# A change to a kernel

A Trainium2 kernel in raw Bass. Each change is traced through the code before it is run; then its result is given, and at the end why.

## The inputs

From the reference program:

~~~python
D_MODEL = 1024
BATCH = 1
SEQ = 4096
DEPTH = 1
CHUNK = 64
N_MIXERS = 4
HEAD_DIM = 64
W_MIX = D_MODEL
N_HEADS = W_MIX // HEAD_DIM
N_KV_HEADS = 4
KV_W = N_KV_HEADS * HEAD_DIM
SWA_WINDOW = 128
SWA_PREV_CHUNKS = SWA_WINDOW // CHUNK - 1
CHUNK_PREV = 8
REL_CLIP = 128
CONV_WIDTH = 3
N_MEM = 256
MEM_HEADS = 4
MEM_HEAD_DIM = 128
MEM_W = MEM_HEADS * MEM_HEAD_DIM
BRANCH_W = W_MIX + MEM_W
DECAY_LORA = 64
ICLR_LORA = 64
RWKV_HEADS = N_HEADS
RWKV_HEAD_DIM = HEAD_DIM
GN_EPS = 64e-5
NORM_EPS = 1e-6
NEG_INF = -1e30
P_A = 3 * W_MIX
P_B = W_MIX + 2 * KV_W
P_C = 3 * W_MIX
P_D = 3 * W_MIX + DECAY_LORA + ICLR_LORA
P_MIX = (P_A, P_B, P_C, P_D)
kernel_name = 'interleaved_chunk_causal_hybrid_trunk'
_drawn_inputs = setup_inputs
def setup_inputs(seed: int = 0) -> dict:
    key = jax.random.key(seed)
    ks = jax.random.split(key, 26)
    f32 = jnp.float32
    def nrm(k, shape, scale):
        return jax.random.normal(k, shape, f32) * scale
    n_a, n_b, n_c, n_d = _n_of(0), _n_of(1), _n_of(2), _n_of(3)
    extra = BRANCH_W + MEM_W
    return {
        'x': nrm(ks[0], (BATCH, SEQ, D_MODEL), 1.0),
        'mem': nrm(ks[1], (BATCH, N_MEM, D_MODEL), 1.0),
        'pre_norm': 1.0 + nrm(ks[2], (DEPTH, D_MODEL), 0.1),
        'post_norm': 1.0 + nrm(ks[3], (DEPTH, D_MODEL), 0.1),
        'mem_norm': 1.0 + nrm(ks[4], (DEPTH, D_MODEL), 0.1),
        'w_mem_kv': nrm(ks[5], (DEPTH, D_MODEL, 2 * MEM_W), D_MODEL ** -0.5),
        'w_out': nrm(ks[6], (DEPTH, BRANCH_W, D_MODEL), BRANCH_W ** -0.5),
        'w_in_a': nrm(ks[7], (n_a, D_MODEL, P_A + extra), D_MODEL ** -0.5),
        'conv_a': nrm(ks[8], (n_a, CONV_WIDTH, W_MIX), CONV_WIDTH ** -0.5),
        'w_in_b': nrm(ks[9], (n_b, D_MODEL, P_B + extra), D_MODEL ** -0.5),
        'sinks_b': nrm(ks[10], (n_b, N_HEADS), 1.0),
        'w_in_c': nrm(ks[11], (n_c, D_MODEL, P_C + extra), D_MODEL ** -0.5),
        'relbias_c': nrm(ks[12], (n_c, N_HEADS, 2 * REL_CLIP + 1), 0.5),
        'w_in_d': nrm(ks[13], (n_d, D_MODEL, P_D + extra), D_MODEL ** -0.5),
        'mu_d': jax.random.uniform(ks[14], (n_d, P_D), f32, 0.0, 1.0),
        'w0_d': jax.random.uniform(ks[15], (n_d, W_MIX), f32, -2.0, 4.0),
        'w2_d': nrm(ks[16], (n_d, DECAY_LORA, W_MIX), DECAY_LORA ** -0.5),
        'a0_d': nrm(ks[17], (n_d, W_MIX), 0.5),
        'a2_d': nrm(ks[18], (n_d, ICLR_LORA, W_MIX), ICLR_LORA ** -0.5),
        'kk_d': 0.85 + nrm(ks[19], (n_d, W_MIX), 0.1),
        'ka_d': 1.0 + nrm(ks[20], (n_d, W_MIX), 0.1),
        'rk_d': nrm(ks[21], (n_d, W_MIX), 0.1),
        'lnw_d': 1.0 + nrm(ks[22], (n_d, W_MIX), 0.1),
        'lnb_d': nrm(ks[23], (n_d, W_MIX), 0.02),
    }
def setup_inputs(seed=0):
    import zlib
    import numpy as np
    out = dict(_drawn_inputs(seed))
    spreads = {}
    factors = {'mem_norm': 7.083}
    for name, (base, spread) in spreads.items():
        noise = np.random.default_rng([zlib.crc32(name.encode()), seed]).standard_normal(out[name].shape)
        drawn = base * np.exp(spread * noise) if base else spread * noise
        out[name] = __import__('jax').numpy.asarray(drawn.astype(out[name].dtype))
    for name, factor in factors.items():
        out[name] = (out[name] * factor).astype(out[name].dtype)
    return out
~~~

## The kernel

This version passes the check below. Parts that the changes do not touch are left out, as marked.

~~~python
from contextlib import ExitStack
import concourse.bass as bass
from concourse import mybir
P = 128
D = 1024
SEQ = 4096
T = 512
NT = SEQ // T
SUB = T // P
KT = D // P
HK = KT // 2
CONV = 3
HALO = CONV - 1
MH = 4
HD = 128
NM = 256
MT = NM // P
BR = D + MH * HD
BT = BR // P
HALF = 512
EPS = 1e-6
SCALE = HD ** -0.5
MACROS = NT // 2
PAIRS = 20
# ... lines 25 to 33 stand in the diff
UNIT_OF = {}
KV_UNIT = {}
for _p in range(ALL_PAIRS):
# ... lines 37 to 47 left out
def count(kinds, p):
    return sum(KINDS[n % PAIRS] in kinds for n in range(p))
def trunk(nc, x, x_t, mem, in_gains, post_g, conv, w_in, w_kv, w_out, out):
# ... lines 51 to 55 left out
    with ExitStack() as ctx:
        base = -(-nc.sbuf_base // 64) * 64
        KB = 1024
        def at(name, offset, shape, dt=f32):
            return nc.alloc_sbuf_tensor_at(name, [P] + list(shape), dt, offset=base + offset)
        def sem(name):
            return ctx.enter_context(nc.semaphore(name))
# ... lines 63 to 85 stand in the diff
        ones = at("ones", C_AT, [P])
        ident = at("ident", C_AT + 512, [P])
# ... lines 88 to 90 left out
        eps = at("eps", C_AT + 1280, [1])
# ... lines 92 to 97 left out
        ysd = at("ysd", C_AT + 1504, [2])
# ... lines 99 to 117 left out
        pt_hi = at("pt_hi", X_AT + 20 * KB, [MT, T], f32r)
        pt_lo = at("pt_lo", X_AT + 24 * KB, [MT, T], f32r)
        mem_raw = at("mem_raw", Z_AT, [MH, T])
# ... lines 121 to 128 stand in the diff
        bank_a = [psum[:, 0, :], psum[:, 1, :]]
        bank_x = psum[:, 2, :]
        bank_b = psum[:, 3, :]
        token_sums = psum[:, 4, :]
# ... lines 133 to 138 left out
        q_kept = nc.dram_tensor("q_kept", [MACROS, MH, 2, P, T], f32, kind="Internal").ap()
        m_kept = nc.dram_tensor("m_kept", [MACROS, MH, 2, P, T], f32, kind="Internal").ap()
        g_kept = nc.dram_tensor("g_kept", [MACROS, KT, 2, P, T], f32, kind="Internal").ap()
        consts_set = sem("consts_set")
# ... lines 143 to 149 stand in the diff
        m_kept_dma = sem("m_kept_dma")
        g_kept_dma = sem("g_kept_dma")
        mem_dma = sem("mem_dma")
        kv_dma = sem("kv_dma")
        w_sum = sem("w_sum")
# ... lines 155 to 160 stand in the diff
        sd_done = sem("sd_done")
        rs_done = sem("rs_done")
        normed = sem("normed")
        t_made = sem("t_made")
        hop_hi_done = sem("hop_hi_done")
        hop_lo_done = sem("hop_lo_done")
# ... lines 167 to 169 left out
        c12_done = sem("c12_done")
        c22_done = sem("c22_done")
        c11_done = sem("c11_done")
        copied = sem("copied")
        silu_done = sem("silu_done")
        z_done = sem("z_done")
        halo_in = sem("halo_in")
        halo_out = sem("halo_out")
        tap2_done = sem("tap2_done")
        tap1_done = sem("tap1_done")
        tap0_done = sem("tap0_done")
        b_used = sem("b_used")
        gated = sem("gated")
# ... lines 183 to 220 left out
        block = ctx.enter_context(nc.Block())
        Y11, Y12 = x_in[:, 0, 0:HK, :], x_in[:, 1, 0:HK, :]
        Y21, Y22 = x_in[:, 0, HK:, :], x_in[:, 1, HK:, :]
        Y_OF = [Y11, Y12, Y12, Y22, Y11, Y21, Y21]
        def flat(ap):
# ... lines 226 to 246 stand in the diff
                             x_t[2 * m + tile][:, half * HK:(half + 1) * HK, :]).then_inc(x_dma[n], 16)
            def load_unit(u, kept):
                slot = u % SLOTS
                sp.wait_ge(unit_done, u - SLOTS + 1)
# ... lines 251 to 273 stand in the diff
                for i in range(PAIRS):
                    p = m * PAIRS + i
                    for r in range(PRODUCTS):
# ... lines 277 to 333 left out
        def _(pool):
# ... lines 335 to 343 left out
            def kept_as(kept, m, f):
                return kept[m, 2 * f:2 * f + 2].rearrange("f t p n -> p (f t) n")
            for p in range(ALL_PAIRS):
                m, i = divmod(p, PAIRS)
                kind = KINDS[i]
                if kind == "q":
                    pool.wait_ge(c12_done, p + 1)
# ... lines 351 to 363 stand in the diff
                if n >= 2:
                    pool.wait_ge(out_dma[n % 2], 16 * (n // 2))
                pool.dma_start(x_res[:, n % 2, :], x[n * P:(n + 1) * P, :]).then_inc(x_res_dma[n % 2], 16)
            pool.wait_ge(gated, 4 * 4 * MACROS)
            load_residual(0)
            load_residual(1)
            for n in range(NT * SUB):
                pool.wait_ge(y_final, 2 * n + 2)
                pool.dma_start(out[n * P:(n + 1) * P, :], x_res[:, n % 2, :]).then_inc(out_dma[n % 2], 16)
                if n + 2 < NT * SUB:
                    load_residual(n + 2)
            for n in range(2):
# ... lines 376 to 391 stand in the diff
                nc.scalar.activation(sums_of(tile)[:, 0:n], token_sums[:, 0:n], ACT.Sqrt, scale=1.0 / D,
                                     bias=eps[:]).then_inc(sd_done, 1)
            def build_hi(u, src):
                slot = u % SLOTS
                if u >= SLOTS:
                    act.wait_ge(unit_done, u - SLOTS + 1)
                    if u < UNITS0:
                        act.wait_ge(slot_kept[slot], 16 * (u // SLOTS))
                nc.scalar.activation(slots[:, slot, 0, :], src, ACT.Copy).then_inc(w_hi, 1)
# ... lines 401 to 407 stand in the diff
            def kv_hi(b, half):
                act.wait_ge(kv_dma, 16 * (b + 1))
                build_hi(KV_UNIT[b, half], raw_kv[:, half, :])
            def operand_hi(m, r):
# ... lines 412 to 424 stand in the diff
                    act.wait_ge(t_made, 4 * m + 4)
                nc.scalar.activation(hop_hi[:, r, :, :], Y_OF[r], ACT.Copy).then_inc(hop_hi_done, 1)
            def evacuate(p, r):
                m, i = divmod(p, PAIRS)
                kind, a = KINDS[i], bank_a[p % 2]
                if r in (R1, R5, R6, R4):
# ... lines 431 to 483 stand in the diff
                if b < MH:
                    if part == 0:
# ... lines 486 to 489 left out
                    nc.scalar.activation(v_t[:], kv_out, ACT.Copy).then_inc(v_copied, 1)
                else:
# ... lines 492 to 515 stand in the diff
                for r in range(PRODUCTS):
                    step = i * PRODUCTS + r
# ... lines 518 to 533 stand in the diff
                            k = step - 45
                            act.wait_ge(mem_dma, 16)
                            if k == 0:
# ... lines 537 to 543 stand in the diff
                        if step == 62:
                            act.wait_ge(normed, NT * KT + KT)
                            act.wait_ge(hop_lo_done, MACROS * PRODUCTS)
                            nc.scalar.activation(mem_hi[:], mem_in[:], ACT.Copy).then_inc(mem_hi_done, 1)
                    if p in KV_AFTER and r in (R5, R6):
# ... lines 549 to 559 stand in the diff
            def query(n):
# ... lines 561 to 633 left out
                    conv_split(step + 4)
# ... lines 635 to 643 stand in the diff
                dve.wait_ge(sd_done, tile + 1)
                dst = sums_of(tile)[:, 0:n]
                nc.vector.reciprocal(dst, dst).then_inc(rs_done, 1)
            def norm(tile, k):
                dve.wait_ge(rs_done, tile + 1)
                row = x_in[:, tile % 2, k, :]
                nc.vector.scalar_tensor_tensor(out=row, in0=row, scalar=gains[:, 0, k:k + 1], in1=sums_of(tile)[:],
# ... lines 651 to 660 stand in the diff
                    dve.wait_ge(t_made, 4 * m + 2)
                    dst, a, b = Y11, Y12, Y11
                else:
                    dve.wait_ge(hop_lo_done, m * PRODUCTS + R2 + 1)
                    dst, a, b = Y21, Y21, Y12
                nc.vector.tensor_tensor(dst, a, b, ALU.subtract).then_inc(t_made, 1)
            def operand_lo(m, r):
                dve.wait_ge(hop_hi_done, m * PRODUCTS + r + 1)
# ... lines 669 to 691 stand in the diff
                slot = u % SLOTS
                dve.wait_ge(w_hi, u + 1)
                nc.vector.tensor_tensor(slots[:, slot, 1, :], unit_source(p, r), slots[:, slot, 0, :].bitcast(f32),
                                        ALU.subtract).then_inc(w_lo, 1)
            def build(u):
                if u < UNITS0:
                    p, r = divmod(u + 1, PRODUCTS)
                    if r in (R5, R6, R3, R7) and u + 1 < UNITS0:
                        weight_sum(p, r)
                    unit_lo(u)
# ... lines 702 to 706 left out
            def keys_values(b):
                dve.wait_ge(kv_hi_done, b + 1)
                if b < MH:
                    nc.vector.tensor_tensor(k_lo[:, b, :], kv_out, k_hi[:, b, :].bitcast(f32),
                                            ALU.subtract).then_inc(kv_lo_done, 1)
                else:
# ... lines 713 to 784 stand in the diff
                elif r != R4:
                    dve.wait_ge({R3: c12_done, R7: c22_done, R2: c11_done}[r], p + 1)
                if kind == "u":
                    dst, done = zb[:, n, HALO:], z_done
                    if r == R4:
                        dve.wait_ge(copied, count("qc", p))
                else:
                    dst, done = mix[:, n, :], (b_used if kind == "b" else gated)
                    if kind == "b":
                        dve.wait_ge(tap0_done, 4 * group + n + 1)
                nc.vector.tensor_tensor(dst, src, dst, ALU.mult).then_inc(done, 1)
            def convolve(p, n):
                group = conv_group(p)
# ... lines 798 to 817 left out
                dst = mix[:, n, :]
                nc.vector.tensor_scalar(dst, z[:, 2:2 + T], w[:, 2:3], None, ALU.mult).then_inc(tap2_done, 1)
                dve.wait_ge(tap2_done, k + 1)
                nc.vector.scalar_tensor_tensor(out=dst, in0=z[:, 1:1 + T], scalar=w[:, 1:2], in1=dst,
                                               op0=ALU.mult, op1=ALU.add).then_inc(tap1_done, 1)
                dve.wait_ge(tap1_done, k + 1)
# ... lines 824 to 857 stand in the diff
            operand_lo(0, R4)
            for p in range(ALL_PAIRS):
                m, i = divmod(p, PAIRS)
                kind = KINDS[i]
                for r in range(PRODUCTS):
# ... lines 863 to 872 left out
                    if kind == "u" and r == R4:
                        convolve(p, 0)
                    if kind == "b" and r in (R1, R5, R6):
# ... lines 876 to 912 stand in the diff
                            inverse(NT, NM)
                        if 58 <= step < 62:
                            dve.wait_ge(rs_done, NT + 1)
# ... lines 916 to 920 left out
                        if step == 63:
                            dve.wait_ge(mem_hi_done, 1)
                            nc.vector.tensor_tensor(mem_lo[:], mem_in[:], mem_hi[:].bitcast(f32),
                                                    ALU.subtract).then_inc(mem_lo_done, 1)
                    if p in KV_AFTER and r in (R5, R6):
# ... lines 926 to 949 stand in the diff
                nc.vector.tensor_tensor(wo_lo[:, k, :], wo_raw[:, k % 4, :], wo_hi[:, k, :].bitcast(f32),
                                        ALU.subtract).then_inc(wo_lo_done, 1)
            def query(n):
                dve.wait_ge(q_hi_done, n + 1)
                nc.vector.tensor_tensor(q_lo[:], q_raw[:], q_hi[:].bitcast(f32), ALU.subtract).then_inc(q_lo_done, 1)
# ... lines 955 to 1043 left out
        def _(pe):
            def product(dst, left, right, first, last):
                (a, b), (c, d) = left, right
# ... lines 1047 to 1056 stand in the diff
                return slots[:, u % SLOTS, 0, :], slots[:, u % SLOTS, 1, :]
            def unit_ready(u):
                if u in BUILT:
                    pe.wait_ge(w_lo, BUILT[u] + 1)
# ... lines 1061 to 1110 left out
            def turn_values(b):
                pe.wait_ge(v_copied, b - MH + 1)
                if b > MH:
                    pe.wait_ge(kv_lo_done, b)
                for a in range(MT):
# ... lines 1116 to 1134 stand in the diff
                    if p - 1 in KV_AFTER and r == R5 and KV_AFTER.index(p - 1) >= MH:
                        turn_values(KV_AFTER.index(p - 1))
# ... lines 1137 to 1190 left out
def kernel(**inputs):
# ... lines 1192 to 1194 left out
    w_in = np.asarray(inputs["w_in_a"])[0]
    w_out = np.asarray(inputs["w_out"])[0]
    w_kv = np.asarray(inputs["w_mem_kv"])[0]
    b_col, c_col, u_col, gate_col, q_col = 0, D, 2 * D, 3 * D, 3 * D + BR
# ... lines 1199 to 1208 stand in the diff
        "mem": np.asarray(inputs["mem"])[0].reshape(NM, KT, P).transpose(2, 1, 0),
        "in_gains": np.stack([np.asarray(inputs[g])[0].reshape(KT, P).T for g in ("pre_norm", "mem_norm")], axis=1),
# ... lines 1211 to 1217 left out
    arrays, args = {}, []
    for name, a in ins.items():
        arrays[f"in_{name}"] = np.ascontiguousarray(a)
        args.append(nc.dram_tensor(f"in_{name}", list(a.shape), mybir.dt.from_np(a.dtype), kind="ExternalInput").ap())
# ... lines 1222 to 1225 left out
~~~

## The check

Each version is built for the chip and then run in the instruction-level simulator with its race detector on. The run must end, and the outputs must be finite and agree with the reference within bounds. A version can fail by a data race, a semaphore race, a deadlock, NaN or inf, wrong values, a read of memory that it has not written, or a refusal by the build. The simulator fills memory that was never written with NaN and refuses most reads of bytes that still belong to an earlier tile.

## Change 1, to the kernel above

~~~diff
--- before.py
+++ after.py
@@ -25,9 +25,11 @@
 PRODUCTS = 7
 ALL_PAIRS = MACROS * PAIRS
 UNITS0 = PAIRS * PRODUCTS
-KINDS = ["q", "q", "m", "m"] + ["c", "u", "b", "g"] * 4
+KINDS = ["m", "m"] + ["c", "u", "b", "g"] * 4 + ["q", "q"]
+FIRST_C, FIRST_Q = 2, 18
 R1, R5, R6, R3, R7, R2, R4 = range(PRODUCTS)
-SLOTS = 6
+SLOTS = 4
+CHUNKS = 6
 UNIT = 2 * HALF
 KV_BLOCKS = 2 * MH
 KV_AFTER = [3 * PAIRS + 10 + b for b in range(KV_BLOCKS)]
@@ -63,23 +65,22 @@
         hop_hi = at("hop_hi", 0, [PRODUCTS, HK, T], f32r)
         hop_lo = at("hop_lo", 56 * KB, [PRODUCTS, HK, T], f32r)
         slots = at("slots", 112 * KB, [SLOTS, 2, HALF], f32r)
-        X_AT = 136 * KB
+        raws = at("raws", 128 * KB, [CHUNKS, HALF])
+        X_AT = 140 * KB
         x_in = at("x_in", X_AT, [2, KT, T])
-        raw_b = at("raw_b", X_AT + 24 * KB, [4, HALF])
-        Z_AT = 168 * KB
+        Z_AT = 172 * KB
         zb = at("zb", Z_AT, [4, HALO + T])
         M_AT = Z_AT + 4 * (HALO + T) * 4
         mix = at("mix", M_AT, [4, T])
-        raw_a = at("raw_a", M_AT, [4, HALF])
         U_AT = M_AT + 8 * KB
         s1 = at("s1", U_AT, [T])
         p5 = at("p5", U_AT + 2 * KB, [T])
         u2 = at("u2", U_AT + 4 * KB, [T])
-        ut = at("ut", U_AT + 6 * KB, [2, T])
-        st = at("st", U_AT + 10 * KB, [T])
-        Q_AT = U_AT + 12 * KB
+        st = at("st", U_AT + 6 * KB, [T])
+        Q_AT = U_AT + 8 * KB
         sqt = at("sqt", Q_AT, [2, T])
         acc = at("acc", Q_AT + 4 * KB, [T])
+        first_sq = at("first_sq", 56 * KB, [2, KT, T])
         S_AT = Q_AT + 6 * KB
         st_w = at("st_w", S_AT, [2, HALF])
         C_AT = S_AT + 4 * KB
@@ -121,8 +122,8 @@
         conv_raw = at("conv_raw", Z_AT + 8 * KB, [KT, P])
         q_raw = at("q_raw", Z_AT + 12 * KB, [T])
         m_raw = at("m_raw", Z_AT + 14 * KB, [T])
-        probs = at("probs", Z_AT + 16 * KB, [SUB, NM])
-        x_res = at("x_res", Z_AT + 20 * KB, [2, D])
+        probs = at("probs", 136 * KB, [SUB, NM])
+        x_res = at("x_res", Z_AT + 16 * KB, [2, D])
         junk = at("junk", Q_AT + 4 * KB, [T])
         post_gain = at("post_gain", S_AT, [D])
         psum = ctx.enter_context(nc.psum_tensor("banks", [P, 8, HALF], f32))
@@ -143,7 +144,7 @@
         small_dma = sem("small_dma")
         post_dma = sem("post_dma")
         x_dma = [sem(f"x_dma{n}") for n in range(4)]
-        raw_dma = sem("raw_dma")
+        raw_dma = [sem(f"raw_dma{n}") for n in range(CHUNKS)]
         slot_dma = [sem(f"slot_dma{n}") for n in range(SLOTS)]
         slot_kept = [sem(f"slot_kept{n}") for n in range(SLOTS)]
         q_kept_dma = sem("q_kept_dma")
@@ -155,6 +156,7 @@
         w_hi = sem("w_hi")
         w_lo = sem("w_lo")
         unit_done = sem("unit_done")
+        first_sq_done = sem("first_sq_done")
         sq_done = sem("sq_done")
         acc_done = sem("acc_done")
         sums_done = sem("sums_done")
@@ -226,21 +228,59 @@
             return ap.rearrange("p a b -> p (a b)")
         def sums_of(tile):
             return st if tile == 1 else acc
-        def raw_of(p):
-            return raw_a if p < 2 else raw_b
+        X11, X21, X22, X12 = range(4)
+        def raw(p, x):
+            return raws[:, (4 * p + x) % CHUNKS, :]
+        def raw_landed(eng, p, x):
+            n = 4 * p + x
+            eng.wait_ge(raw_dma[n % CHUNKS], 16 * (n // CHUNKS + 1))
         def unit_source(p, r):
-            raw = raw_of(p)
-            return [raw[:, 0, :], st_w[:, 0, :], st_w[:, 1, :], st_w[:, 0, :], st_w[:, 1, :], raw[:, 1, :], raw[:, 3, :]][r]
+            return [raw(p, X11), st_w[:, 0, :], st_w[:, 1, :], st_w[:, 0, :], st_w[:, 1, :], raw(p, X12), raw(p, X22)][r]
+        TEMP = {R3: u2, R7: p5, R2: s1}
+        OF = {R3: 1, R7: 3, R2: 0, R4: 2}
+        ORDER = {R3: 1, R7: 2, R2: 3, R4: 4}
+        def temp_free(eng, p, r):
+            kind = KINDS[p % PAIRS]
+            if kind in "qc":
+                eng.wait_ge({R3: c12_done, R7: c22_done, R2: c11_done}[r], p + 1)
+            elif kind == "m":
+                eng.wait_ge(silu_done, 4 * count("mg", p) + ORDER[r])
+            else:
+                eng.wait_ge({"u": z_done, "b": b_used, "g": gated}[kind], 4 * conv_group(p) + ORDER[r])
         def sums_before(p, r):
             return 4 * p + min(r, 4)
         def conv_group(p):
-            return (p // PAIRS) * 4 + (p % PAIRS - 4) // 4
+            return (p // PAIRS) * 4 + (p % PAIRS - FIRST_C) // 4
+        def added_before(tile):
+            return (tile - 2) * (KT - 1)
+        def zb_free(eng, p):
+            m, i = divmod(p, PAIRS)
+            if KINDS[i] == "q":
+                if i > FIRST_Q:
+                    eng.wait_ge(q_kept_dma, 16 * (2 * m + 1))
+                else:
+                    eng.wait_ge(tap0_done, 4 * 4 * (m + 1))
+                    eng.wait_ge(halo_out, 2 * 4 * (m + 1))
+            elif i > FIRST_C:
+                eng.wait_ge(tap0_done, 4 * conv_group(p))
+                eng.wait_ge(halo_out, 2 * conv_group(p))
+            elif m:
+                eng.wait_ge(q_kept_dma, 16 * 2 * m)
+        def normed_for(m, block):
+            return 2 * KT * m + (("11", "12", "22", "21") if m == 0 else ("11", "21", "12", "22")).index(block) * HK + HK
         def prefetch_steps(m):
             return (45, 55, 58), (66, 76, 79)
         @block.sync
         def _(sp):
-            def load_raw(p):
-                sp.dma_start(flat(raw_of(p)), w_in[p]).then_inc(raw_dma, 16)
+            def load_raw(p, x):
+                n = 4 * p + x
+                if n >= CHUNKS:
+                    q, y = divmod(n - CHUNKS, 4)
+                    if y in (X11, X21):
+                        sp.wait_ge(w_sum, sums_before(q, R7))
+                    else:
+                        sp.wait_ge(w_lo, q * PRODUCTS + (R2 if y == X12 else R4) + 1)
+                sp.dma_start(raw(p, x), w_in[p, x]).then_inc(raw_dma[n % CHUNKS], 16)
             def load_x(n, m):
                 tile, half = n % 2, n // 2
                 sp.dma_start(x_in[:, tile, half * HK:(half + 1) * HK, :],
@@ -251,23 +291,27 @@
                 sp.dma_start(flat(slots[:, slot, :, :].bitcast(f32)), w_split[kept]).then_inc(slot_dma[slot], 16)
             load_x(0, 0)
             load_x(2, 0)
-            load_raw(0)
+            load_raw(0, X11)
             load_x(1, 0)
+            load_raw(0, X21)
+            load_raw(0, X22)
             load_x(3, 0)
+            load_raw(0, X12)
             for u in range(UNITS0):
                 p, r = divmod(u, PRODUCTS)
                 slot = u % SLOTS
                 sp.wait_ge(w_lo, u + 1)
                 sp.dma_start(w_split[u], flat(slots[:, slot, :, :].bitcast(f32))).then_inc(slot_kept[slot], 16)
-                if r == R4 and p + 1 < PAIRS:
-                    if p + 1 == 2:
-                        sp.wait_ge(hop_lo_done, R3 + 1)
-                    load_raw(p + 1)
+                if r == R1 and p + 1 < PAIRS:
+                    load_raw(p + 1, X11)
+                    load_raw(p + 1, X21)
+                if r == R3 and p + 1 < PAIRS:
+                    load_raw(p + 1, X22)
+                    load_raw(p + 1, X12)
                 if (p, r) == (3, R4):
                     sp.wait_ge(hop_lo_done, PRODUCTS)
-                    for n in range(3):
+                    for n in range(4):
                         load_x(n, 1)
-            load_x(3, 1)
             for n in range(SLOTS):
                 sp.wait_ge(slot_kept[n], 16 * len(range(n, UNITS0, SLOTS)))
             for m in range(1, MACROS):
@@ -351,13 +395,13 @@
                     pool.wait_ge(c22_done, p + 1)
                     pool.wait_ge(c11_done, p + 1)
                     pool.wait_ge(copied, count("qc", p) + 1)
-                    pool.dma_start(kept_as(q_kept, m, i), zb[:, :, HALO:]).then_inc(q_kept_dma, 16)
+                    pool.dma_start(kept_as(q_kept, m, i - FIRST_Q), zb[:, :, HALO:]).then_inc(q_kept_dma, 16)
                 if kind == "m":
                     pool.wait_ge(silu_done, 4 * (count("mg", p) + 1))
-                    pool.dma_start(kept_as(m_kept, m, i - 2), mix[:]).then_inc(m_kept_dma, 16)
+                    pool.dma_start(kept_as(m_kept, m, i), mix[:]).then_inc(m_kept_dma, 16)
                 if kind == "g":
                     pool.wait_ge(gated, 4 * (count("g", p) + 1))
-                    pool.dma_start(kept_as(g_kept, m, (i - 4) // 4), mix[:]).then_inc(g_kept_dma, 16)
+                    pool.dma_start(kept_as(g_kept, m, (i - FIRST_C) // 4), mix[:]).then_inc(g_kept_dma, 16)
             pool.wait_ge(w_lo, UNITS0)
             pool.dma_start(post_gain[:], post_g).then_inc(post_dma, 16)
             def load_residual(n):
@@ -376,16 +420,19 @@
                 pool.wait_ge(out_dma[n], 16 * NT * SUB // 2)
         @block.scalar
         def _(act):
+            def first_squares(tile, k):
+                act.wait_ge(x_dma[tile + 2 * (k // HK)], 16)
+                nc.scalar.activation(first_sq[:, tile, k:k + 2, :], x_in[:, tile, k:k + 2, :],
+                                     ACT.Square).then_inc(first_sq_done, 1)
             def square(tile, k):
-                src = x_in[:, tile % 2, k, :] if tile < NT else None
+                src = x_in[:, tile % 2, k, :]
                 act.wait_ge(x_dma[tile % 2 + 2 * (k // HK)], 16 * (tile // 2 + 1))
                 if k == 0:
-                    if tile > 1:
-                        act.wait_ge(normed, tile * KT)
+                    act.wait_ge(normed, tile * KT)
                     nc.scalar.activation(sums_of(tile)[:], src, ACT.Square).then_inc(sq_done, 1)
                 else:
-                    if tile * (KT - 1) + k > 2:
-                        act.wait_ge(acc_done, tile * (KT - 1) + k - 2)
+                    if added_before(tile) + k > 2:
+                        act.wait_ge(acc_done, added_before(tile) + k - 2)
                     nc.scalar.activation(sqt[:, k % 2, :], src, ACT.Square).then_inc(sq_done, 1)
             def root(tile, n=T):
                 act.wait_ge(sums_done, tile + 1)
@@ -401,7 +448,7 @@
             def unit_hi(u):
                 p, r = divmod(u, PRODUCTS)
                 if r in (R1, R2, R4):
-                    act.wait_ge(raw_dma, 16 * (p + 1))
+                    raw_landed(act, p, {R1: X11, R2: X12, R4: X22}[r])
                 else:
                     act.wait_ge(w_sum, sums_before(p, r))
                 build_hi(u, unit_source(p, r))
@@ -412,13 +459,15 @@
                 if m:
                     act.wait_ge(unit_done, UNIT_OF[m * PAIRS - 1, r] + 1)
                 if r == R1:
-                    act.wait_ge(normed, m * 2 * KT + HK)
+                    act.wait_ge(normed, normed_for(m, "11"))
                 elif r == R5:
                     act.wait_ge(t_made, 4 * m + 1)
                 elif r == R6:
                     act.wait_ge(t_made, 4 * m + 2)
                 elif r == R3:
-                    act.wait_ge(normed, (m + 1) * 2 * KT)
+                    act.wait_ge(normed, normed_for(m, "22"))
+                elif r == R2:
+                    act.wait_ge(normed, normed_for(m, "21"))
                 elif r == R7:
                     act.wait_ge(t_made, 4 * m + 3)
                 elif r == R4:
@@ -431,53 +480,34 @@
                     act.wait_ge(unit_done, UNIT_OF[p, r] + 1)
                 if r == R1:
                     if p:
-                        act.wait_ge(c11_done, p)
+                        temp_free(act, p - 1, R2)
                     nc.scalar.activation(s1[:], a, ACT.Copy).then_inc(s1_done, 1)
                 elif r == R5:
                     if p:
-                        act.wait_ge(c22_done, p)
+                        temp_free(act, p - 1, R7)
                     nc.scalar.activation(p5[:], bank_x, ACT.Copy).then_inc(p5_done, 1)
                 elif r == R6:
                     if p:
-                        act.wait_ge(c12_done, p)
+                        temp_free(act, p - 1, R3)
                     nc.scalar.activation(u2[:], a, ACT.Copy).then_inc(u2_done, 1)
                 elif r == R4 and kind in "qc":
-                    if kind == "c":
-                        act.wait_ge(q_kept_dma, 16 * 2 * (m + 1))
-                        if conv_group(p):
-                            act.wait_ge(tap0_done, 4 * conv_group(p))
-                            act.wait_ge(halo_out, 2 * conv_group(p))
-                    elif i:
-                        act.wait_ge(q_kept_dma, 16 * (2 * m + 1))
-                    elif m:
-                        act.wait_ge(tap0_done, 4 * 4 * m)
-                        act.wait_ge(halo_out, 2 * 4 * m)
+                    zb_free(act, p)
                     nc.scalar.activation(zb[:, 2, HALO:], a, ACT.Copy).then_inc(copied, 1)
                 if kind in "mg" and r in (R3, R7, R2, R4):
-                    n = 4 * count("mg", p)
                     if kind == "m":
                         if r == R3:
-                            if i == 2 and m:
+                            if i:
+                                act.wait_ge(m_kept_dma, 16 * (2 * m + 1))
+                            elif m:
                                 act.wait_ge(g_kept_dma, 16 * 4 * m)
-                            elif i == 2:
-                                act.wait_ge(w_lo, 2 * PRODUCTS)
-                            else:
-                                act.wait_ge(m_kept_dma, 16 * (2 * m + 1))
-                    if r == R3:
-                        act.wait_ge(c12_done, p + 1)
-                        dst, src = (ut if kind == "g" else mix)[:, 0 if kind == "g" else 1, :], ut[:, 0, :]
-                    elif r == R7:
-                        act.wait_ge(c22_done, p + 1)
-                        dst, src = (ut if kind == "g" else mix)[:, 1 if kind == "g" else 3, :], ut[:, 1, :]
-                    elif r == R2:
-                        act.wait_ge(c11_done, p + 1)
-                        dst, src = (ut if kind == "g" else mix)[:, 0, :], ut[:, 0, :]
-                    elif kind == "g":
-                        if conv_group(p):
+                    if r == R4:
+                        if kind == "g" and conv_group(p):
                             act.wait_ge(gated, 4 * conv_group(p))
-                        dst, src = st[:], a
+                        dst, src = (st[:] if kind == "g" else mix[:, OF[r], :]), a
                     else:
-                        dst, src = mix[:, 2, :], a
+                        act.wait_ge({R3: c12_done, R7: c22_done, R2: c11_done}[r], p + 1)
+                        src = TEMP[r][:]
+                        dst = src if kind == "g" else mix[:, OF[r], :]
                     nc.scalar.activation(dst, src, ACT.Silu).then_inc(silu_done, 1)
             def keys_values(b, part):
                 act.wait_ge(unit_done, KV_UNIT[b, 1] + 1)
@@ -492,24 +522,22 @@
                     act.wait_ge(v_turned_done, b - MH + 1)
                     nc.scalar.activation(v_hi[:, :, (b - MH) * HD:(b - MH + 1) * HD],
                                          v_turned.rearrange("p (a d) -> p a d", a=MT), ACT.Copy).then_inc(kv_hi_done, 1)
-            for k in range(KT):
-                square(0, k)
+            act.wait_ge(consts_set, 5)
+            nc.scalar.activation(ysd[:, 0:1], eps[:], ACT.Sqrt)
+            for k in range(0, KT, 2):
+                first_squares(0, k)
+            root(0)
             unit_hi(0)
-            act.wait_ge(consts_set, 5)
-            root(0)
-            for k in range(KT):
-                square(1, k)
+            for k in range(0, KT, 2):
+                first_squares(1, k)
+            root(1)
             operand_hi(0, R1)
             unit_hi(1)
-            root(1)
+            operand_hi(0, R5)
             unit_hi(2)
-            operand_hi(0, R5)
+            operand_hi(0, R6)
             unit_hi(3)
-            operand_hi(0, R6)
-            unit_hi(4)
-            operand_hi(0, R3)
-            unit_hi(5)
-            for r in (R7, R2, R4):
+            for r in (R3, R7, R2, R4):
                 operand_hi(0, r)
             for p in range(ALL_PAIRS):
                 m, i = divmod(p, PAIRS)
@@ -518,16 +546,14 @@
                     evacuate(p, r)
                     if m == 0 and step + SLOTS < UNITS0:
                         unit_hi(step + SLOTS)
-                    if m == 0 and step >= UNITS0 - HK:
-                        square(3, step - UNITS0 + KT)
-                    if m and m + 1 < MACROS and i == PAIRS - 1:
+                    if m + 1 < MACROS and i == PAIRS - 1:
                         operand_hi(m + 1, r)
                     if m + 1 < MACROS:
                         for half, (squares, sums, norms) in enumerate(prefetch_steps(m)):
                             tile = 2 * (m + 1) + half
-                            if 0 <= step - squares < (HK if m == 0 and half else KT):
+                            if 0 <= step - squares < KT:
                                 square(tile, step - squares)
-                            if step == sums + 1 and not (m == 0 and half):
+                            if step == sums + 1:
                                 root(tile)
                     else:
                         if 45 <= step < 45 + KT:
@@ -537,7 +563,7 @@
                                 act.wait_ge(normed, NT * KT)
                                 nc.scalar.activation(acc[:, 0:NM], mem_in[:, k, :], ACT.Square).then_inc(sq_done, 1)
                             else:
-                                act.wait_ge(acc_done, NT * (KT - 1) + k - 2)
+                                act.wait_ge(acc_done, added_before(NT) + k - 2)
                                 nc.scalar.activation(sqt[:, k % 2, 0:NM], mem_in[:, k, :], ACT.Square).then_inc(sq_done, 1)
                         if step == 56:
                             root(NT, NM)
@@ -549,11 +575,6 @@
                         kv_hi(KV_AFTER.index(p), r - R5)
                     if p - 1 in KV_AFTER and r in (R1, R6):
                         keys_values(KV_AFTER.index(p - 1), (r == R6) * 1)
-                if p == PAIRS - 1:
-                    operand_hi(1, R1)
-                    root(3)
-                    for r in (R5, R6, R3, R7, R2, R4):
-                        operand_hi(1, r)
             def wo_split(k):
                 act.wait_ge(wo_dma[k % 4], 16 * (k // 4 + 1))
                 nc.scalar.activation(wo_hi[:, k, :], wo_raw[:, k % 4, :], ACT.Copy).then_inc(wo_hi_done, 1)
@@ -635,9 +656,9 @@
         @block.vector
         def _(dve):
             def add_square(tile, k, n=T):
-                dve.wait_ge(sq_done, tile * KT + k + 1)
+                dve.wait_ge(sq_done, (tile - 2) * KT + k + 1)
                 if k > 1:
-                    dve.wait_ge(acc_done, tile * (KT - 1) + k - 1)
+                    dve.wait_ge(acc_done, added_before(tile) + k - 1)
                 dst = sums_of(tile)[:, 0:n]
                 nc.vector.tensor_tensor(dst, sqt[:, k % 2, 0:n], dst, ALU.add).then_inc(acc_done, 1)
             def inverse(tile, n=T):
@@ -651,10 +672,10 @@
                                                op0=ALU.mult, op1=ALU.mult).then_inc(normed, 1)
             def token_sum(m, n):
                 if n == 0:
-                    dve.wait_ge(normed, m * 2 * KT + KT + HK)
+                    dve.wait_ge(normed, normed_for(m, "12"))
                     dst, a, b = Y12, Y12, Y11
                 elif n == 1:
-                    dve.wait_ge(normed, (m + 1) * 2 * KT)
+                    dve.wait_ge(normed, normed_for(m, "22"))
                     dve.wait_ge(hop_lo_done, m * PRODUCTS + R5 + 1)
                     dst, a, b = Y12, Y22, Y12
                 elif n == 2:
@@ -669,23 +690,25 @@
                 nc.vector.tensor_tensor(hop_lo[:, r, :, :], Y_OF[r], hop_hi[:, r, :, :].bitcast(f32),
                                         ALU.subtract).then_inc(hop_lo_done, 1)
             def weight_sum(p, r):
-                raw = raw_of(p)
-                dve.wait_ge(raw_dma, 16 * (p + 1))
                 u = p * PRODUCTS + r
                 if r == R5:
+                    raw_landed(dve, p, X21)
+                    raw_landed(dve, p, X22)
                     if p:
                         dve.wait_ge(w_lo, u - R5 - PRODUCTS + R3 + 1)
-                    args = st_w[:, 0, :], raw[:, 2, :], raw[:, 3, :], ALU.add
+                    args = st_w[:, 0, :], raw(p, X21), raw(p, X22), ALU.add
                 elif r == R6:
+                    raw_landed(dve, p, X11)
                     dve.wait_ge(w_sum, sums_before(p, R5))
-                    args = st_w[:, 1, :], st_w[:, 0, :], raw[:, 0, :], ALU.subtract
+                    args = st_w[:, 1, :], st_w[:, 0, :], raw(p, X11), ALU.subtract
                 elif r == R3:
+                    raw_landed(dve, p, X12)
                     dve.wait_ge(w_lo, u - R3 + R5 + 1)
                     dve.wait_ge(w_sum, sums_before(p, R6))
-                    args = st_w[:, 0, :], raw[:, 1, :], st_w[:, 1, :], ALU.subtract
+                    args = st_w[:, 0, :], raw(p, X12), st_w[:, 1, :], ALU.subtract
                 else:
                     dve.wait_ge(w_lo, u - R7 + R6 + 1)
-                    args = st_w[:, 1, :], raw[:, 0, :], raw[:, 2, :], ALU.subtract
+                    args = st_w[:, 1, :], raw(p, X11), raw(p, X21), ALU.subtract
                 nc.vector.tensor_tensor(*args).then_inc(w_sum, 1)
             def unit_lo(u):
                 p, r = divmod(u, PRODUCTS)
@@ -713,72 +736,35 @@
                     cols = slice((b - MH) * HD, (b - MH + 1) * HD)
                     nc.vector.tensor_tensor(v_lo[:, :, cols], v_turned.rearrange("p (a d) -> p a d", a=MT),
                                             v_hi[:, :, cols].bitcast(f32), ALU.subtract).then_inc(kv_lo_done, 1)
-            OF = {R3: 1, R7: 3, R2: 0, R4: 2}
-            ORDER = {R3: 1, R7: 2, R2: 3, R4: 4}
             def add(p, r):
                 m, i = divmod(p, PAIRS)
                 kind = KINDS[i]
-                n = OF[r]
                 dve.wait_ge(unit_done, UNIT_OF[p, r] + 1)
                 if r == R3:
                     dve.wait_ge(u2_done, p + 1)
-                    src, other, done = bank_x, u2, c12_done
+                    src, done = bank_x, c12_done
                 elif r == R7:
                     dve.wait_ge(p5_done, p + 1)
-                    src, other, done = bank_a[p % 2], p5, c22_done
+                    src, done = bank_a[p % 2], c22_done
                 else:
                     dve.wait_ge(s1_done, p + 1)
-                    src, other, done = bank_b, s1, c11_done
+                    src, done = bank_b, c11_done
+                dst = TEMP[r][:]
                 if kind in "qc":
                     if r == R3:
-                        if kind == "c":
-                            dve.wait_ge(q_kept_dma, 16 * 2 * (m + 1))
-                        elif i:
-                            dve.wait_ge(q_kept_dma, 16 * (2 * m + 1))
-                        if conv_group(p) and kind == "c":
-                            dve.wait_ge(tap0_done, 4 * conv_group(p))
-                            dve.wait_ge(halo_out, 2 * conv_group(p))
-                        elif m and not i:
-                            dve.wait_ge(tap0_done, 4 * 4 * m)
-                            dve.wait_ge(halo_out, 2 * 4 * m)
-                    dst = zb[:, n, HALO:]
-                else:
-                    slot = 1 if r == R7 else 0
-                    dst = ut[:, slot, :]
-                    if kind == "m" or (KINDS[i - 1] == "m" and r != R2):
-                        done_before = 4 * count("mg", p) + ({R3: -1, R7: -2, R2: 1}[r])
-                        if done_before > 0:
-                            dve.wait_ge(silu_done, done_before)
-                    group = conv_group(p)
-                    if kind == "u":
-                        if r == R2:
-                            dve.wait_ge(z_done, 4 * group + 1)
-                        elif group and r == R3:
-                            dve.wait_ge(gated, 4 * group)
-                    if kind == "b":
-                        if r == R2:
-                            dve.wait_ge(b_used, 4 * group + 1)
-                        else:
-                            dve.wait_ge(z_done, 4 * group + (3 if r == R3 else 2))
-                    if kind == "g":
-                        if r == R2:
-                            dve.wait_ge(gated, 4 * group + 1)
-                        else:
-                            dve.wait_ge(b_used, 4 * group + (3 if r == R3 else 2))
-                nc.vector.tensor_tensor(dst, src, other[:], ALU.add).then_inc(done, 1)
+                        zb_free(dve, p)
+                    dst = zb[:, OF[r], HALO:]
+                nc.vector.tensor_tensor(dst, src, TEMP[r][:], ALU.add).then_inc(done, 1)
             def use(p, r):
                 m, i = divmod(p, PAIRS)
                 kind, n, group = KINDS[i], OF[r], conv_group(p)
-                if kind not in "ubg":
-                    return
-                k = 4 * group + ORDER[r]
-                if r == R4 and kind != "g":
+                if r != R4:
+                    src = TEMP[r][:]
+                elif kind == "g":
+                    src = st[:]
+                else:
                     dve.wait_ge(unit_done, UNIT_OF[p, R4] + 1)
                     src = bank_a[p % 2]
-                elif r == R4:
-                    src = st[:]
-                else:
-                    src = ut[:, 1 if r == R7 else 0, :]
                 if kind == "g":
                     dve.wait_ge(silu_done, 4 * count("mg", p) + ORDER[r])
                     dve.wait_ge(b_used, 4 * group + ORDER[r])
@@ -824,34 +810,28 @@
                 dve.wait_ge(halo_in, k + 1)
                 nc.vector.scalar_tensor_tensor(out=dst, in0=z[:, 0:T], scalar=w[:, 0:1], in1=dst,
                                                op0=ALU.mult, op1=ALU.add).then_inc(tap0_done, 1)
-            for k in range(1, KT):
-                add_square(0, k)
             dve.wait_ge(small_dma, 32)
-            build(0)
             inverse(0)
             for k in range(HK):
                 norm(0, k)
-            for k in range(1, KT):
-                add_square(1, k)
+            build(0)
+            inverse(1)
             operand_lo(0, R1)
-            build(1)
-            for k in range(HK, KT):
-                norm(0, k)
-            inverse(1)
             for k in range(HK):
                 norm(1, k)
             token_sum(0, 0)
+            build(1)
             for k in range(HK, KT):
                 norm(1, k)
-            build(2)
             operand_lo(0, R5)
             token_sum(0, 1)
-            build(3)
+            build(2)
             operand_lo(0, R6)
             token_sum(0, 2)
-            build(4)
+            build(3)
             operand_lo(0, R3)
-            build(5)
+            for k in range(HK, KT):
+                norm(0, k)
             operand_lo(0, R7)
             operand_lo(0, R2)
             token_sum(0, 3)
@@ -876,37 +856,30 @@
                         convolve(p, r - R1 + 1)
                     if m == 0:
                         build(step + SLOTS)
-                    if m == 0 and step > UNITS0 - HK:
-                        add_square(3, step - UNITS0 + KT - 1)
-                    if m and m + 1 < MACROS and i == PAIRS - 1:
+                    if m + 1 < MACROS and i == PAIRS - 1:
                         if r:
                             operand_lo(m + 1, r - 1)
-                        if r == R6:
-                            token_sum(m + 1, 1)
-                        if r == R3:
-                            token_sum(m + 1, 2)
-                        if r == R4:
-                            token_sum(m + 1, 3)
-                    if m > 1 and i == 0 and r == R1:
+                        if r in (R6, R3, R4):
+                            token_sum(m + 1, {R6: 1, R3: 2, R4: 3}[r])
+                    if m and i == 0 and r == R1:
                         operand_lo(m, R4)
                     if m + 1 < MACROS:
                         for half, (squares, sums, norms) in enumerate(prefetch_steps(m)):
                             tile = 2 * (m + 1) + half
-                            if 0 < step - 1 - squares < (HK if m == 0 and half else KT):
+                            if 0 < step - 1 - squares < KT:
                                 add_square(tile, step - 1 - squares)
-                            if not (m == 0 and half):
-                                if step == sums + 2:
-                                    inverse(tile)
-                                if 0 <= step - norms < KT:
-                                    norm(tile, step - norms)
-                        if step == 92 and m:
+                            if step == sums + 2:
+                                inverse(tile)
+                            if 0 <= step - norms < KT:
+                                norm(tile, step - norms)
+                        if step == 92:
                             token_sum(m + 1, 0)
                     else:
                         if 45 < step - 1 < 45 + KT:
                             k = step - 1 - 45
-                            dve.wait_ge(sq_done, NT * KT + k + 1)
+                            dve.wait_ge(sq_done, (NT - 2) * KT + k + 1)
                             if k > 1:
-                                dve.wait_ge(acc_done, NT * (KT - 1) + k - 1)
+                                dve.wait_ge(acc_done, added_before(NT) + k - 1)
                             nc.vector.tensor_tensor(acc[:, 0:NM], sqt[:, k % 2, 0:NM], acc[:, 0:NM],
                                                     ALU.add).then_inc(acc_done, 1)
                         if step == 57:
@@ -926,24 +899,6 @@
                         kv_lo(KV_AFTER.index(p), r - R5)
                     if p - 1 in KV_AFTER and r == R3:
                         keys_values(KV_AFTER.index(p - 1))
-                if p == PAIRS - 1:
-                    add_square(3, KT - 1)
-                    operand_lo(1, R1)
-                    inverse(3)
-                    for k in range(HK):
-                        norm(3, k)
-                    token_sum(1, 0)
-                    for k in range(HK, KT):
-                        norm(3, k)
-                    operand_lo(1, R5)
-                    token_sum(1, 1)
-                    operand_lo(1, R6)
-                    token_sum(1, 2)
-                    operand_lo(1, R3)
-                    operand_lo(1, R7)
-                    operand_lo(1, R2)
-                    token_sum(1, 3)
-                    operand_lo(1, R4)
             use(ALL_PAIRS - 1, R4)
             def wo_split(k):
                 dve.wait_ge(wo_hi_done, k + 1)
@@ -1047,10 +1002,17 @@
                 nc.tensor.matmul(dst, a, c, start=first, stop=False, skip_group_check=True)
                 nc.tensor.matmul(dst, a, d, start=False, stop=False, skip_group_check=True)
                 return nc.tensor.matmul(dst, b, c, start=False, stop=last, skip_group_check=True)
-            def sum_tokens(tile, n=T):
-                pe.wait_ge(acc_done, (tile + 1) * (KT - 1))
+            def sum_first(tile):
                 if tile:
                     pe.wait_ge(sd_done, tile)
+                for k in range(KT):
+                    if k % 2 == 0:
+                        pe.wait_ge(first_sq_done, tile * HK + k // 2 + 1)
+                    op = nc.tensor.matmul(token_sums, ones[:], first_sq[:, tile, k, :], start=k == 0, stop=k == KT - 1)
+                op.then_inc(sums_done, 1)
+            def sum_tokens(tile, n=T):
+                pe.wait_ge(acc_done, added_before(tile + 1))
+                pe.wait_ge(sd_done, tile)
                 nc.tensor.matmul(token_sums[:, 0:n], ones[:], sums_of(tile)[:, 0:n], start=True,
                                  stop=True).then_inc(sums_done, 1)
             def unit(u):
@@ -1116,19 +1078,16 @@
                     op = nc.tensor.transpose(v_turned[:, a * HD:(a + 1) * HD], v_t[:, a * P:(a + 1) * P], ident[:])
                 op.then_inc(v_turned_done, 1)
             pe.wait_ge(consts_set, 5)
-            sum_tokens(0)
+            sum_first(0)
+            sum_first(1)
             for p in range(ALL_PAIRS):
                 m, i = divmod(p, PAIRS)
                 for r in range(PRODUCTS):
                     step = i * PRODUCTS + r
                     multiply(p, r)
-                    if p == 0 and r == R1:
-                        sum_tokens(1)
-                    if p == PAIRS and r == R1:
-                        sum_tokens(3)
                     if m + 1 < MACROS:
                         for half, (squares, sums, norms) in enumerate(prefetch_steps(m)):
-                            if step == sums and not (m == 0 and half):
+                            if step == sums:
                                 sum_tokens(2 * (m + 1) + half)
                     elif step == 55:
                         sum_tokens(NT, NM)
@@ -1199,10 +1158,12 @@
     def columns(w, col):
         return w[:, col:col + P].reshape(2, HK, P, P).transpose(2, 0, 1, 3).reshape(P, 2, HALF)
     def pair(col):
-        return np.stack([columns(w_in, col), columns(w_in, col + P)], axis=1).reshape(P, 4 * HALF)
-    cols = [q_col, q_col + 2 * P, gate_col + D, gate_col + D + 2 * P]
+        first, second = columns(w_in, col), columns(w_in, col + P)
+        return np.stack([first[:, 0], second[:, 0], second[:, 1], first[:, 1]])
+    cols = [gate_col + D, gate_col + D + 2 * P]
     for j in range(0, KT, 2):
         cols += [c + j * P for c in (c_col, u_col, b_col, gate_col)]
+    cols += [q_col, q_col + 2 * P]
     ins = {
         "x": np.asarray(inputs["x"])[0],
         "x_t": np.asarray(inputs["x"])[0].reshape(NT, T, KT, P).transpose(0, 3, 2, 1),
~~~

### Trace

1. Hunks in order, facts only.
 - KINDS becomes `["m", "m"] + ["c", "u", "b", "g"] * 4 + ["q", "q"]`; SLOTS goes 6→4; CHUNKS is 6.
 - SBUF: `raws` is new at 128 KB, `x_in` moves to 140 KB, zb/mix to 172 KB; `ut`, `raw_a` and `raw_b` go; `first_sq` lies at 56 KB; `probs` moves, and `x_res` is now at Z_AT + 16 KB.
 - `raw_dma` becomes six semaphores; `first_sq_done` is new.
 - Helpers: `raw`, `raw_landed`, `temp_free`, `zb_free`, `normed_for`, `added_before`.
 - SP loads quarter chunks, and all four x loads for m=1 are together.
 - Pool uses `i - FIRST_Q`, `i`, `i - FIRST_C` for kept indices.
 - ACT: `first_squares`, a dummy Sqrt into `ysd`, new `operand_hi` waits, Silu reading TEMP.
 - DVE: sums work in place in u2/p5/s1; `use` is rewritten; prologue and last-pair blocks are reordered.
 - PE: `sum_first` replaces the squares reduction of tiles 0 and 1.
 - Host: weights stacked as [4, P, HALF], columns reordered.

2. Layout. slots end at 112+16=128 KB, raws at 140 KB, x_in at 172 KB. U_AT = Z_AT+16416 and C_AT = U_AT+18 KB, so C_AT = 190 KB+16416. Before, it was 168 KB+16416+22 KB, the same. No growth.

3. Does `first_sq` (56 to 88 KB) collide with `hop_lo`? The first `operand_lo(0, R1)` follows `inverse(1)`, which has `dve.wait_ge(sd_done, tile + 1)` at 2. `root(1)` needs sums_done 2, the end of the second PE sum. PE waits first_sq_done 1..4, then 5..8, matching four activations per tile. Every byte is written before PE reads it, and the old use ends before the new.

4. Prologue counts. Norms run tile 0 low (4), tile 1 low (8), tile 1 high (12), tile 0 high (16): blocks 11, 12, 22, 21, as `normed_for(0, ...)` says. For m=1, tile 2 gives 20 and 24 (11, 21), tile 3 gives 28 and 32 (12, 22); that matches as well. `operand_hi(0, R5)` waits t_made 1, made by `token_sum(0, 0)` before `build(1)`; `unit_hi(1)` waits w_sum 1, made inside `build(0)`. No cycle shows.

5. Raw chunks. Chunk n=6 is (p=1, X22), replacing chunk 0 (p=0, X11): wait w_sum ≥ sums_before(0, R7) = 4, the last sum reading X11. R1's own hi/lo reads of X11 precede that sum: DVE issues `unit_lo(0)` earlier, and SP itself waited w_lo 1. Chunk 7 replaces X21 under the same wait. Chunk 8, (2, X11), replaces X22 of p=0 and waits w_lo 7, the R4 unit. Chunk 9, (2, X21), replaces X12 and waits w_lo 6. Each semaphore has one DMA outstanding. The host stack first0, second0, second1, first1 matches X11, X21, X22, X12 in all seven products.

6. TEMP reuse. At p=1 R6, ACT overwrites u2 after `temp_free(act, 0, R3)`: silu_done ≥ 1, the Silu that read u2. For a u pair z_done, for b b_used, for g gated cover it; for q and c the c12/c22/c11 counts do. `zb_free` covers c after q (q_kept_dma 32·m) and q after the last convolution (tap0_done 16(m+1), halo_out 8(m+1)).

7. x_res at Z_AT+16384 overlaps the last 32 bytes of mix, which ends at Z_AT+16416. Can the residual load meet the p=77 `g_kept` DMA still reading mix? Pool waits gated 64 and, at p=79, the c counts at 80. `zb_free` for p=79 waits q_kept_dma 112, the p=78 DMA issued behind `g_kept` on the same queue. The Trainium skill's DMA page says that when a later descriptor completes on one engine's queue, an earlier one has finished reading. So the chip orders it through that chain; whether the race detector credits the chain is not shown. A possible fault, not a certain one.

8. `use`. The diff removes `if kind not in "ubg":` and `return`. What happens for another kind? The context line after the pair loop is `use(ALL_PAIRS - 1, R4)`, printed without a guard. ALL_PAIRS−1 = 79, i=19, and KINDS[19] is now "q"; before it was "g". Tracing the new body: r is R4, kind is not g, so DVE waits `unit_done, UNIT_OF[79, R4] + 1` and takes `src = bank_a[1]`. The g arm is skipped; the `elif r != R4` arm is skipped; kind is not u, so `dst, done = mix[:, 2, :], gated`; kind is not b, so no further wait. DVE runs `nc.vector.tensor_tensor(dst, src, dst, ALU.mult).then_inc(done, 1)`.

9. What does that stray instruction meet?
 - ACT's `evacuate(79, R4)` copies bank_a[1] into zb after the same unit_done wait. Two engines access one PSUM bank on the same partitions with nothing between them; the PSUM page of the Trainium skill says ScalarE-read with VectorE-read also raises the collision error.
 - mix[2] lies at Z_AT+12320 to 14368. The tail's `q_raw` is at Z_AT+12288 to 14336 and `m_raw` starts at 14336. Both overlap the DVE read and write. The loads are left out, but a wait on gated at 64 would not cover this 65th increment.
 - The product itself is needed by nobody: the g tiles were stored at p=77.

10. The other calls of `use` are inside left-out lines 863 to 872. If they rely on the removed return, p=0 (kind m) at R3 would have DVE multiply mix[1] while ACT's Silu writes mix[1], both behind c12_done 1 only: again an unordered pair, reading bytes possibly not yet written, with early gated increments. If they are guarded, step 9 still stands.

11. The dummy Sqrt writes `ysd[:, 0:1]` from eps after consts_set 5, and the legality of its operands is plain. mem_raw now reuses zb after the last q store; its waits are left out, so nothing is claimed.

12. Weighing. The counts, slots and prologue close. The removed return leaves `use(79, R4)` executing on a q pair: an unordered DVE access to bank_a[1] beside ACT, and an unordered rewrite of mix[2] beside the tail's loads. Unguarded calls in the loop would give the same class of failure from pair 0 on, with a never-written read as the alternative. Step 7 ranks below, as only possible. The forecast is a data race reported first.

Verdict before the run: it fails with a data race (chance of passing: 14 in 100).

### Result

The version failed with a data race.

~~~text
PsumBankConflict: PSUM bank conflict (core 0): Activation READ(banks) and the earlier DVE READ(banks) both use PSUM bank 1, partitions 0-31, and nothing orders them: the earlier instruction is DVE instruction #1140 and engine Activation is only synchronized with DVE instructions through #1138.
Prior Instruction I-7663 : DVE TensorTensor wait:S[unit_done]>=576 out=[dt.float32@mix_55_set+1024:[[2048, 128], [1, 512]]] in=[dt.float32@banks_set+512:[[4096, 128], [1, 512]], dt.float32@mix_55_set+1024:[[2048, 128], [1, 512]]] op=AluOpType.mult  update:S[gated]++1
Current Instruction I-3835 : ACT Activation wait:S[q_kept_dma]>=112 out=[dt.float32@zb_54_set+1030:[[2056, 128], [1, 512]]] in=[dt.float32@banks_set+512:[[4096, 128], [1, 512]], 0, 1, 0] func=ActivationFunctionType.Copy  update:S[copied]++1
~~~

## Trying a fix

Steps 8 and 9 found it. DVE instruction #1140, the TensorTensor updating `gated`, is `use(79, R4)`; the Activation Copy updating `copied` is `evacuate(79, R4)`. Both read PSUM bank 1. Restoring the kind guard inside `use` covers the tail call and any unguarded call in left-out lines.

~~~diff
--- before.py
+++ after.py
@@ -759,4 +759,6 @@
                 m, i = divmod(p, PAIRS)
                 kind, n, group = KINDS[i], OF[r], conv_group(p)
+                if kind not in "ubg":
+                    return
                 if r != R4:
                     src = TEMP[r][:]
~~~

Pair 79 now returns before touching bank 1 or mix, leaving only ACT's copy. The 16 g pairs still give 64 `gated` increments, the count Pool waits for. No space or wait changes. The main risk is a fault that the first one hid, such as the residual load over the last 32 bytes of mix from step 7, or one in the unprinted tail; the chain through `q_kept_dma` makes the former less likely. Chance of passing: 77 in 100.

The patched version passed the check.

With the guard restored the check meets no further fault; the patched version was not run on a chip. The patch cures the fault and gives up nothing, because "u", "b" and "g" pairs still do all their products. The call `use(ALL_PAIRS - 1, R4)` is now dead and could be deleted. Whether left-out calls needed the guard, the run does not show.

## Why change 1 failed

Two engines that access one PSUM bank in the same quadrant of 32 partitions need an order between them, even when neither writes. The Trainium skill's PSUM page gives that rule: overlapping ScalarE and VectorE reads of one bank and quadrant raise `PSUM_COLLISION` and mostly return wrong data. Before the change pair 79 was "g", so `use` took `st` as its source, after a wait on `silu_done`. Not run on a chip.

The trace in hindsight. Steps 8 and 9 decided it.

Step 5's "Each semaphore has one DMA outstanding" is true, though offered without a line: each reuse of a chunk waits for `w_sum` or `w_lo` counts that follow its landing.

Step 10 rested on left-out lines. The report names only pair 79's access; unguarded calls in the loop would have failed from pair 0 on, as steps 10 and 12 have it, so the left-out calls have no such fault of their own. Step 7's doubt about `x_res` over the last 32 bytes of mix closes for the simulator: the patched version keeps that layout and passes. The unordered rewrite of mix[2] beside the tail's loads in step 9 was not reported, and it goes with the stray instruction.

To carry over. When a change reorders a table of kinds and drops a guard by kind from a helper, check every call of that helper, especially one with a fixed index after the loop, against the new kinds, and see what memory it then reads and writes.
